# A change to a kernel

A Trainium2 kernel in Tile. Each change is traced through the code before it is run; then its result is given, and at the end why.

## The inputs

From the reference program:

~~~python
D_MODEL = 1024
BATCH = 1
SEQ = 512
DEPTH = 2
HEAD_DIM = 64
ROT_DIM = HEAD_DIM // 4
ROPE_THETA = 500000.0
NORM_EPS = 1e-6
D_FF = 2816
MOBA_HEADS = 8
MOBA_BLOCK = 256
MOBA_TOPK = 3
MOBA_Q_CHUNK = 64
MOBA_WIDTH = MOBA_HEADS * HEAD_DIM
GMLP_GROUPS = 8
GMLP_GROUP_DIM = 64
GMLP_CHUNK = 128
GMLP_WIDTH = GMLP_GROUPS * GMLP_GROUP_DIM
EVEN_IN = 3 * MOBA_WIDTH + 2 * GMLP_WIDTH
EVEN_OUT = MOBA_WIDTH + GMLP_WIDTH
DIFF_HEADS = 8
DIFF_QK_DIM = HEAD_DIM
DIFF_V_DIM = 2 * HEAD_DIM
DIFF_QK_WIDTH = DIFF_HEADS * 2 * DIFF_QK_DIM
DIFF_WIDTH = DIFF_HEADS * DIFF_V_DIM
ODD_IN = 2 * DIFF_QK_WIDTH + DIFF_WIDTH
DIFF_Q_BLOCK = 128
N_EVEN = (DEPTH + 1) // 2
N_ODD = DEPTH // 2
kernel_name = 'hybrid_moba_gmlp_diffattn_macaron'
_gather_blocks = jax.vmap(jax.vmap(lambda tab, idx: tab[idx]))
_drawn_inputs = setup_inputs
def setup_inputs(seed: int = 0) -> dict:
    key = jax.random.key(seed)
    ks = iter(jax.random.split(key, 32))
    nrm = lambda shape, scale: jax.random.normal(next(ks), shape, jnp.float32) * scale
    gain = lambda shape: 1.0 + nrm(shape, 0.02)
    return {
        'x': nrm((BATCH, SEQ, D_MODEL), 1.0),
        'ffn_pre_norm': gain((DEPTH, D_MODEL)),
        'ffn_pre_w_gate': nrm((DEPTH, D_MODEL, D_FF), D_MODEL ** -0.5),
        'ffn_pre_w_up': nrm((DEPTH, D_MODEL, D_FF), D_MODEL ** -0.5),
        'ffn_pre_w_down': nrm((DEPTH, D_FF, D_MODEL), D_FF ** -0.5),
        'mix_norm': gain((DEPTH, D_MODEL)),
        'ffn_post_norm': gain((DEPTH, D_MODEL)),
        'ffn_post_w_gate': nrm((DEPTH, D_MODEL, D_FF), D_MODEL ** -0.5),
        'ffn_post_w_up': nrm((DEPTH, D_MODEL, D_FF), D_MODEL ** -0.5),
        'ffn_post_w_down': nrm((DEPTH, D_FF, D_MODEL), D_FF ** -0.5),
        'even_w_in': nrm((N_EVEN, D_MODEL, EVEN_IN), D_MODEL ** -0.5),
        'even_w_out': nrm((N_EVEN, EVEN_OUT, D_MODEL), EVEN_OUT ** -0.5),
        'gmlp_ln_g': gain((N_EVEN, GMLP_GROUPS, GMLP_GROUP_DIM)),
        'gmlp_ln_b': nrm((N_EVEN, GMLP_GROUPS, GMLP_GROUP_DIM), 0.02),
        'gmlp_w_s': nrm((N_EVEN, GMLP_GROUPS, GMLP_CHUNK, GMLP_CHUNK), GMLP_CHUNK ** -0.5),
        'gmlp_b_s': 1.0 + nrm((N_EVEN, GMLP_GROUPS, GMLP_CHUNK), 0.02),
        'odd_w_in': nrm((N_ODD, D_MODEL, ODD_IN), D_MODEL ** -0.5),
        'odd_w_out': nrm((N_ODD, DIFF_WIDTH, D_MODEL), DIFF_WIDTH ** -0.5),
        'diff_lambda_q1': nrm((N_ODD, DIFF_QK_DIM), 0.1),
        'diff_lambda_k1': nrm((N_ODD, DIFF_QK_DIM), 0.1),
        'diff_lambda_q2': nrm((N_ODD, DIFF_QK_DIM), 0.1),
        'diff_lambda_k2': nrm((N_ODD, DIFF_QK_DIM), 0.1),
        'diff_subln_g': gain((N_ODD, DIFF_V_DIM)),
        'final_norm': gain((D_MODEL,)),
    }
def setup_inputs(seed=0):
    import zlib
    import numpy as np
    out = dict(_drawn_inputs(seed))
    spreads = {}
    factors = {'ffn_pre_norm': 4.38,
     'mix_norm': 2.799,
     'ffn_post_norm': 5.684,
     'gmlp_ln_g': 21.991,
     'gmlp_ln_b': 22.312,
     'gmlp_b_s': 6.495,
     'diff_lambda_q2': 2.931,
     'diff_subln_g': 56.296,
     'final_norm': 8.488}
    for name, (base, spread) in spreads.items():
        noise = np.random.default_rng([zlib.crc32(name.encode()), seed]).standard_normal(out[name].shape)
        drawn = base * np.exp(spread * noise) if base else spread * noise
        out[name] = __import__('jax').numpy.asarray(drawn.astype(out[name].dtype))
    for name, factor in factors.items():
        out[name] = (out[name] * factor).astype(out[name].dtype)
    return out
~~~

## The kernel

This version passes the check below.

~~~python
import math
from contextlib import ExitStack
import numpy as np
import concourse.bass as bass
import concourse.tile as tile
from concourse import mybir
from concourse.masks import make_identity
from concourse._compat import with_exitstack
F32 = mybir.dt.float32
F32R = mybir.dt.float32r
I32 = mybir.dt.int32
AF = mybir.ActivationFunctionType
OP = mybir.AluOpType
AX = mybir.AxisListType
P = 128
T = 512
D = 1024
KT = D // P
TT = T // P
FF = 2816
NF = FF // P
HF = NF // 2
EPS = 1e-6
BIG = 3.0e38
LAMBDA_INIT = 0.8 - 0.6 * math.exp(-0.3 * 1)
@with_exitstack
def trunk_kernel(ctx: ExitStack, tc: tile.TileContext, a, out):
    nc = tc.nc
    const = ctx.enter_context(tc.tile_pool(name="const", bufs=1))
    act = ctx.enter_context(tc.tile_pool(name="act", bufs=1))
    wp = ctx.enter_context(tc.tile_pool(name="wp", bufs=3))
    sm = ctx.enter_context(tc.tile_pool(name="sm", bufs=2))
    ps = ctx.enter_context(tc.tile_pool(name="ps", bufs=8, space=bass.MemoryType.PSUM))
    def bank(name):
        return ps.tile([P, 512], F32, name=name, tag="bank")
    BUFS = {"h": 23, "qk": 12, "tmp": 6, "row": 4}
    def t2k(tag, name, dt=F32):
        return act.tile([P, T], dt, name=name, tag=tag, bufs=BUFS[tag])
    def tmp(name, dt=F32):
        return t2k("tmp", name, dt)
    RAW, SPLIT, AHEAD = 3, 3, 2
    class Stream:
        def __init__(self):
            self.slots, self.chunks, self.pend = [], [], {}
            self.loaded, self.halves, self.cur = [], [], 0
        def add(self, srcs, fn):
            first = len(self.chunks)
            self.chunks += srcs
            self.slots.append((first, len(self.chunks), fn))
        def later(self, n, fn):
            self.pend.setdefault(self.cur + n, []).append(fn)
        def load_to(self, n):
            while len(self.loaded) < min(n, len(self.halves) + RAW, len(self.chunks)):
                src = self.chunks[len(self.loaded)]
                raw = wp.tile([P, src.shape[1]], F32, name="w_raw", tag="raw", bufs=RAW)
                nc.scalar.dma_start(raw, src)
                self.loaded.append(raw)
        def split_to(self, n):
            while len(self.halves) < min(n, len(self.chunks)):
                self.load_to(len(self.halves) + 1)
                raw = self.loaded[len(self.halves)]
                hi = wp.tile(raw.shape, F32R, name="w_hi", tag="whi", bufs=SPLIT)
                lo = wp.tile(raw.shape, F32R, name="w_lo", tag="wlo", bufs=SPLIT)
                nc.scalar.activation(hi, raw, AF.Copy)
                nc.vector.tensor_sub(lo, raw, hi.bitcast(F32))
                self.halves.append((hi, lo))
        def run(self):
            for i, (first, end, fn) in enumerate(self.slots):
                self.split_to(end)
                self.load_to(end + AHEAD)
                if i + 1 < len(self.slots):
                    self.split_to(self.slots[i + 1][1])
                self.step()
                fn(*self.halves[first:end])
            self.drain()
        def step(self):
            self.cur += 1
            for aux in self.pend.pop(self.cur, ()):
                aux()
        def drain(self):
            while self.pend:
                self.step()
    st = Stream()
    def mm3(o, sh, sl, mh, ml, first, last):
        nc.tensor.matmul(o, sh, mh, start=first, stop=False)
        nc.tensor.matmul(o, sh, ml, start=False, stop=False)
        nc.tensor.matmul(o, sl, mh, start=False, stop=last)
    x = [act.tile([P, T], F32, name=f"x{k}", tag=f"x{k}") for k in range(KT)]
    gains = const.tile([P, 7, KT], F32, name="gains")
    nc.scalar.dma_start(gains, a["gains"])
    ident = const.tile([P, P], F32, name="ident")
    make_identity(nc, ident)
    ones1 = const.tile([P, 1], F32, name="ones1")
    nc.vector.memset(ones1, 1.0)
    def rsqrt(dst, src, scale, n):
        v = sm.tile([P, n], F32, name="rs_v")
        nc.vector.tensor_scalar(v, src, scale, EPS, op0=OP.mult, op1=OP.add)
        h = sm.tile([P, n], I32, name="rs_h")
        nc.vector.tensor_scalar(h, v.bitcast(I32), 1, None, op0=OP.arith_shift_right)
        y = sm.tile([P, n], I32, name="rs_y")
        nc.vector.tensor_scalar(y, h, -1.0, float(0x5F3759DF), op0=OP.mult, op1=OP.add)
        y = y.bitcast(F32)
        for it in range(3):
            t = sm.tile([P, n], F32, name="rs_t")
            nc.vector.scalar_tensor_tensor(t, y, -0.5, y, op0=OP.mult, op1=OP.mult)
            nc.vector.tensor_mul(t, t, v)
            z = dst if it == 2 else sm.tile([P, n], F32, name="rs_z")
            nc.vector.scalar_tensor_tensor(z, t, 1.5, y, op0=OP.add, op1=OP.mult)
            y = z
    class Norm:
        def __init__(self, idx):
            self.idx = idx
            self.hi, self.lo = {}, {}
            self.acc = None
        def gain(self, k):
            return gains[:, self.idx, k:k + 1]
        def split(self, k):
            g = self.gain(k)
            hi = act.tile([P, T], F32R, name=f"xh{k}", tag=f"xh{k}")
            lo = act.tile([P, T], F32R, name=f"xl{k}", tag=f"xl{k}")
            nc.scalar.activation(hi, x[k], AF.Copy, scale=g)
            nc.vector.scalar_tensor_tensor(lo, x[k], g, hi.bitcast(F32), op0=OP.mult, op1=OP.subtract)
            self.hi[k], self.lo[k] = hi, lo
        def square(self, k, by_act=False):
            if k == KT - 1:
                self.sq = t2k("row", "sq")
                nc.scalar.activation(self.sq, x[k], AF.Square)
                return
            new = self.acc is None
            if new:
                self.acc = t2k("row", "acc")
            sq = self.acc if new else tmp("sq")
            if by_act:
                nc.scalar.activation(sq, x[k], AF.Square)
            else:
                nc.gpsimd.tensor_mul(sq, x[k], x[k])
            if not new:
                nc.gpsimd.tensor_add(self.acc, self.acc, sq)
        def feed(self, k):
            self.split(k)
            self.square(k)
        def sums(self):
            pc = bank("pc")
            for t in range(TT):
                s = slice(t * P, (t + 1) * P)
                nc.tensor.matmul(pc[:, t:t + 1], self.acc[:, s], ones1, start=True, stop=False)
                nc.tensor.matmul(pc[:, t:t + 1], self.sq[:, s], ones1, start=False, stop=True)
            self.col = sm.tile([P, TT], F32, name="rcol", bufs=2)
            rsqrt(self.col, pc[:, :TT], 1.0 / D, TT)
        def spread(self, keep_psum=False):
            self.row = bcast_row(self.col, "R", keep_psum)
        def finish_soon(self):
            st.later(1, self.sums)
            st.later(2, self.spread)
    def bcast_row(col, name, keep_psum=False):
        pr = bank("pr")
        for t in range(TT):
            nc.tensor.transpose(pr[:, t * P:(t + 1) * P], col[:, t:t + 1].to_broadcast([P, P]), ident)
        if keep_psum:
            return pr
        row = t2k("row", name)
        nc.scalar.activation(row, pr, AF.Copy)
        return row
    def split(src, name, tag):
        hi, lo = t2k(tag, name + "h", F32R), t2k(tag, name + "l", F32R)
        nc.scalar.activation(hi, src, AF.Copy)
        nc.vector.tensor_sub(lo, src, hi.bitcast(F32))
        return hi, lo
    def project(b, w, norm, ks=range(KT)):
        for k in ks:
            s = slice(k * P, (k + 1) * P)
            mm3(b, w[0][:, s], w[1][:, s], norm.hi[k], norm.lo[k], k == 0, k == KT - 1)
    def ffn(which, norm, feed):
        gu, wd = a[f"gu{which}"], a[f"wd{which}"]
        H = {}
        def product(f, pg, pu):
            g = tmp("g")
            nc.vector.tensor_mul(g, pg, norm.row)
            nc.scalar.activation(g, g, AF.Silu)
            u = tmp("u")
            nc.vector.tensor_mul(u, pu, norm.row)
            nc.vector.tensor_mul(u, u, g)
            H[f] = split(u, "h", "h")
        def first(wg, wu):
            norm.finish_soon()
            pg, pu = bank("pg"), bank("pu")
            for ks in (range(KT - 1), range(KT - 1, KT)):
                for b, w in ((pg, wg), (pu, wu)):
                    project(b, w, norm, ks)
            st.later(2, lambda: product(0, pg, pu))
        banks = {}
        def gate(f):
            def fn(w):
                banks[f] = bank("pg")
                project(banks[f], w, norm)
            return fn
        def up(f):
            def fn(w):
                b = bank("pu")
                project(b, w, norm)
                product(f, banks[f], b)
            return fn
        def down(half, d, f0, f1):
            def fn(w):
                if f0 == 0:
                    banks["y"] = bank("py")
                py = banks["y"]
                for f in range(f0, f1):
                    s = slice((f - f0) * P, (f - f0 + 1) * P)
                    h = H[half * HF + f]
                    mm3(py, w[0][:, s], w[1][:, s], h[0], h[1], f == 0, f == HF - 1)
                if f1 == HF:
                    nc.vector.scalar_tensor_tensor(x[d], py, 0.5, x[d], op0=OP.mult, op1=OP.add)
                    if half == 1:
                        feed(d)
            return fn
        for half in range(2):
            for f in range(half * HF, (half + 1) * HF):
                if f == 0:
                    st.add([gu[f, 0], gu[f, 1]], first)
                else:
                    st.add([gu[f, 0]], gate(f))
                    st.add([gu[f, 1]], up(f))
            for d in range(KT):
                for f0, f1 in ((0, 6), (6, HF)):
                    st.add([wd[half, d][:, f0 * P:f1 * P]], down(half, d, f0, f1))
    def out_proj(w, halves, hi, lo, feed):
        py = {}
        def mul(d, ws, ks):
            for k in ks:
                s = slice(((d % 2) * 4 + k % 4) * P, ((d % 2) * 4 + k % 4 + 1) * P)
                mm3(py[d], ws[0][:, s], ws[1][:, s], hi[k], lo[k],
                    k == halves[0][0], k == halves[1][-1])
        def done(d):
            nc.vector.tensor_add(x[d], py[d], x[d])
            feed(d)
        def begin(p):
            def fn(ws):
                for d in (2 * p, 2 * p + 1):
                    py[d] = bank("py")
                    mul(d, ws, halves[0])
            return fn
        def end(p):
            def fn(ws):
                for d in (2 * p, 2 * p + 1):
                    mul(d, ws, halves[1])
                    done(d)
            return fn
        def end_early(wa, wb):
            done_ks = {d: [] for d in range(4)}
            for k in halves[1]:
                for d in range(4):
                    if k in hi:
                        mul(d, (wa, wb)[d // 2], [k])
                        done_ks[d].append(k)
                st.step()
            st.drain()
            for d in range(4):
                mul(d, (wa, wb)[d // 2], [k for k in halves[1] if k not in done_ks[d]])
                done(d)
        st.add([w[0, 0]], begin(0))
        st.add([w[1, 0]], begin(1))
        st.add([w[0, 1], w[1, 1]], end_early)
        for p in (2, 3):
            st.add([w[p, 0]], begin(p))
            st.add([w[p, 1]], end(p))
    mask = const.tile([P, 512], F32, name="mask")
    nc.gpsimd.memset(mask, 0.0)
    nc.gpsimd.affine_select(mask[:, 384:], mask[:, 384:], pattern=[[-1, P]], compare_op=OP.is_ge,
                            fill=-BIG, base=0, channel_multiplier=1)
    NSW = 2
    swaps = []
    for i in range(NSW):
        t = const.tile([P, T], F32, name=f"swap{i}")
        nc.gpsimd.memset(t, 0.0)
        swaps.append(t)
    n_swap = [0]
    def rope_tables(norm):
        both = []
        for n in range(2):
            t = t2k("row", "rope")
            nc.scalar.dma_start(t, a["rope"][:, n])
            nc.gpsimd.tensor_mul(t, t, norm.row)
            both.append(t)
        return both
    def rotated(pq, tables):
        cr, sr = tables
        raw = tmp("raw")
        nc.scalar.activation(raw, pq, AF.Copy)
        sw = swaps[n_swap[0] % NSW]
        n_swap[0] += 1
        for h in (0, 64):
            nc.sync.dma_start(sw[h:h + 8], raw[h + 8:h + 16])
            nc.sync.dma_start(sw[h + 8:h + 16], raw[h:h + 8])
        q = tmp("q")
        nc.vector.tensor_mul(q, pq, cr)
        nc.gpsimd.tensor_mul(sw, sw, sr)
        nc.gpsimd.tensor_add(q, q, sw)
        hi, lo = tmp("qh", F32R), tmp("ql", F32R)
        nc.scalar.activation(hi, q, AF.Copy)
        nc.vector.tensor_sub(lo, q, hi.bitcast(F32))
        return hi, lo
    class Pair:
        def __init__(self):
            self.QS, self.KH, self.KL = [], [], []
        def q(self, b, tables):
            hi, lo = rotated(b, tables)
            for h in range(2):
                r = slice(h * 64, h * 64 + 64)
                t = t2k("qk", "qs", F32R)
                nc.sync.dma_start(t[0:64].bitcast(F32), hi[r].bitcast(F32))
                nc.sync.dma_start(t[64:128].bitcast(F32), lo[r].bitcast(F32))
                self.QS.append(t)
        def k(self, b, tables):
            hi, lo = rotated(b, tables)
            for h in range(2):
                r = slice(h * 64, h * 64 + 64)
                for src, lst in ((hi, self.KH), (lo, self.KL)):
                    t = t2k("qk", "ks", F32R)
                    nc.sync.dma_start(t[0:64].bitcast(F32), src[r].bitcast(F32))
                    nc.sync.dma_start(t[64:128].bitcast(F32), src[r].bitcast(F32))
                    lst.append(t)
        def scores(self, c, su, o, ebufs):
            nm = sm.tile([P, TT], F32, name="nm")
            es, ss = [], []
            for i in range(TT):
                n = P * (i + 1)
                nn = max(n, 256)
                if i < 2:
                    if i == 0:
                        b = bank("s")
                    s = b[:, i * 256:(i + 1) * 256]
                else:
                    s = bank("s")
                q = self.QS[c][:, i * P:(i + 1) * P]
                nc.tensor.matmul(s[:, :nn], q, self.KH[c][:, :nn], start=True, stop=False)
                nc.tensor.matmul(s[:, :nn], q, self.KL[c][:, :nn], start=False, stop=True)
                ss.append(s)
            for i in range(TT):
                n = P * (i + 1)
                e = act.tile([P, n], F32, name=f"e{i}", tag=f"e{i}", bufs=ebufs)
                nc.vector.tensor_tensor_reduce(e, ss[i][:, :n], mask[:, 512 - n:], -0.125, BIG,
                                               op0=OP.add, op1=OP.min, accum_out=nm[:, i:i + 1])
                nc.scalar.activation(e, e, AF.Exp, bias=nm[:, i:i + 1], scale=-1.0,
                                     accum_out=su[:, o + i:o + i + 1])
                es.append(e)
            return es
    def transposed(probs):
        out_, pts = [], []
        for j in range(TT):
            n = (TT - j) * P
            pt = pts[2][:, 256:] if j == 3 else bank("pt")
            for i in range(j, TT):
                nc.tensor.transpose(pt[:, (i - j) * P:(i - j + 1) * P], probs[i][:, j * P:(j + 1) * P], ident)
            pts.append(pt)
        for j in range(TT):
            n = (TT - j) * P
            pt = pts[j]
            hi = act.tile([P, n], F32 if j == TT - 1 else F32R, name=f"ph{j}", tag=f"ph{j}")
            nc.scalar.activation(hi, pt[:, :n], AF.Copy)
            lo = None
            if j < TT - 1:
                lo = act.tile([P, n], F32R, name=f"pl{j}", tag=f"pl{j}")
                nc.vector.tensor_sub(lo, pt[:, :n], hi.bitcast(F32))
            out_.append((hi, lo))
        return out_
    def attend(v, cols, pt):
        vh, vl, vw = v
        o = bank("o")
        for j in range(TT):
            hi, lo = pt[j]
            oo = o[:, j * P:]
            if j == TT - 1:
                nc.tensor.matmul(oo, vw[:, cols], hi, start=False, stop=True)
            else:
                mm3(oo, vh[j][:, cols], vl[j][:, cols], hi, lo, j == 0, False)
        return o
    def evac_value(t, b, c, vh, vl, vw):
        if t == TT - 1:
            nc.scalar.activation(vw, b, AF.Copy, scale=c)
        else:
            nc.scalar.activation(vh[t], b, AF.Copy, scale=c)
            nc.vector.scalar_tensor_tensor(vl[t], b, c, vh[t].bitcast(F32), op0=OP.mult, op1=OP.subtract)
    def project_tokens(w, norm, begin, evac):
        b = []
        def part(c):
            def fn(ws):
                if c == 0:
                    begin()
                    b.extend(bank("pv") for _ in range(TT))
                for e in range(2):
                    k = 2 * c + e
                    s = slice(e * 512, e * 512 + 512)
                    for t in range(TT):
                        r = slice(t * P, (t + 1) * P)
                        mm3(b[t], norm.hi[k][:, r], norm.lo[k][:, r], ws[0][:, s], ws[1][:, s],
                            k == 0, k == KT - 1)
                if c == 3:
                    evac(b)
            return fn
        for c in range(4):
            st.add([w[c]], part(c))
    def qk_slots(w, norm, tables, pair, hold, after):
        def fn(o):
            def go(ws):
                b = bank("pq")
                project(b, ws, norm)
                def evac():
                    (pair.q if o == 0 else pair.k)(b, tables())
                    if o == 1:
                        after()
                if hold:
                    st.later(hold - o, evac)
                else:
                    evac()
            return go
        st.add([w[0]], fn(0))
        st.add([w[1]], fn(1))
    def even_mixer(norm, feed):
        mh, ml = {}, {}
        box = {}
        wsh, wsl = [], []
        gh, gl, cen, u = {}, {}, {}, {}
        s2 = sm.tile([P, TT, 8], F32, name="ln_s2", bufs=1)
        rs = sm.tile([P, TT, 8], F32, name="ln_rs", bufs=1)
        def begin():
            norm.finish_soon()
            st.later(3, lambda: box.update(rope=rope_tables(norm)))
            for c in range(2):
                ws = tmp("ws")
                nc.scalar.dma_start(ws, a["ws"][:, c * T:(c + 1) * T])
                v = ws.rearrange("p (g t) -> p g t", t=P)
                nc.gpsimd.affine_select(v, v, pattern=[[0, 4], [1, P]], compare_op=OP.is_ge, fill=0.0,
                                        base=0, channel_multiplier=-1)
                hi, lo = split(ws, "ws", "qk")
                wsh.append(hi)
                wsl.append(lo)
            for n, src in (("lng", a["ln"][0]), ("lnb", a["ln"][1])):
                box[n] = act.tile([P, T], F32, name=n, tag="e3", bufs=EB)
                nc.scalar.dma_start(box[n], src)
            bs = act.tile([P, T], F32, name="bs", tag="e3", bufs=EB)
            nc.scalar.dma_start(bs, a["bs"])
            box["bs"] = bs.rearrange("p (m t) -> p m t", t=P)
        def by_group(g):
            return g.rearrange("p (g d) -> p g d", d=64)
        def evac_gate(b):
            for t in range(TT):
                g = t2k("qk", "gv")
                nc.scalar.activation(g, b[t], AF.Gelu_apprx_tanh, scale=norm.col[:, t:t + 1])
                cen[t] = g
            for t in range(TT):
                st.later(1 + t // 2, lambda t=t: center(t))
            st.later(3, finish_gate)
        def center(t):
            g = cen[t]
            mean = sm.tile([P, 8], F32, name="ln_m")
            nc.vector.tensor_reduce(mean, by_group(g), axis=AX.X, op=OP.add)
            nc.vector.tensor_scalar(mean, mean, 1.0 / 64, None, op0=OP.mult)
            nc.vector.tensor_tensor(by_group(g), by_group(g), mean[:, :, None].to_broadcast([P, 8, 64]),
                                    op=OP.subtract)
            sq = tmp("sq")
            nc.gpsimd.tensor_mul(sq, g, g)
            nc.vector.tensor_reduce(s2[:, t], by_group(sq), axis=AX.X, op=OP.add)
        def finish_gate():
            rsqrt(rs.rearrange("p t g -> p (t g)"), s2.rearrange("p t g -> p (t g)"), 1.0 / 64, TT * 8)
            for t in range(TT):
                g = cen[t]
                nc.vector.tensor_tensor(by_group(g), by_group(g),
                                        rs[:, t, :, None].to_broadcast([P, 8, 64]), op=OP.mult)
                nc.gpsimd.tensor_mul(g, g, box["lng"])
                nc.gpsimd.tensor_add(g, g, box["lnb"])
            st.later(1, lambda: [split_gate(t) for t in range(TT)])
        def split_gate(t):
            gh[t], gl[t] = split(cen[t], "g", "h")
        project_tokens(a["eg"], norm, begin, evac_gate)
        def unit(c):
            def fn(ws):
                b = bank("pu")
                project(b, ws, norm)
                w = t2k("qk", "u")
                nc.vector.tensor_mul(w, b, norm.row)
                nc.scalar.activation(w, w, AF.Gelu_apprx_tanh)
                u[c] = w
            return fn
        for c in range(4):
            st.add([a["eu"][c]], unit(c))
        def mix_group(m):
            s = slice(m * P, (m + 1) * P)
            mix = tmp("mix")
            mixv = mix.rearrange("p (n t) -> p n t", t=P)
            for nn in range(2):
                b = bank("mixp")
                for e in range(2):
                    n = 2 * nn + e
                    w = slice((m % 2) * 256, (m % 2 + 1) * 256)
                    mm3(b[:, e * 256:(e + 1) * 256], gh[n][:, s], gl[n][:, s],
                        wsh[m // 2][:, w], wsl[m // 2][:, w], True, True)
                bv = b.rearrange("p (n g t) -> p n g t", n=2, g=2)
                for h in range(2):
                    r = slice(h * 64, h * 64 + 64)
                    nc.vector.tensor_tensor(mixv[r, 2 * nn:2 * nn + 2], bv[r, :, h],
                                            box["bs"][r, m:m + 1, :].to_broadcast([64, 2, P]), op=OP.add)
            nc.vector.tensor_mul(mix, mix, u[m])
            mh[4 + m], ml[4 + m] = split(mix, "m", "h")
        def begin_values():
            for m in range(4):
                st.later(1 + m, lambda m=m: mix_group(m))
        def evac_values(b):
            vh = [t2k("h", "vh", F32R) for _ in range(TT - 1)]
            vl = [t2k("h", "vl", F32R) for _ in range(TT - 1)]
            vw = t2k("h", "vw")
            for t in range(TT):
                evac_value(t, b[t], norm.col[:, t:t + 1], vh, vl, vw)
            box["v"] = (vh, vl, vw)
        project_tokens(a["ev"], norm, begin_values, evac_values)
        def head(p, pair, h):
            keep = {}
            def s():
                keep["su"] = sm.tile([P, TT], F32, name="su")
                keep["e"] = pair.scores(h, keep["su"], 0, EB)
                su = keep["su"]
                nc.vector.reciprocal(su, su)
                for i, e in enumerate(keep["e"]):
                    nc.gpsimd.tensor_scalar(e, e, su[:, i:i + 1], 0.0, op0=OP.mult, op1=OP.add)
            def t():
                keep["pt"] = transposed(keep["e"])
            def o():
                o_ = attend(box["v"], slice(p * P, (p + 1) * P), keep["pt"])
                if h == 0:
                    mh[p], ml[p] = t2k("h", "mh", F32R), t2k("h", "ml", F32R)
                r = slice(h * 64, h * 64 + 64)
                nc.scalar.activation(mh[p][r], o_[r], AF.Copy)
                nc.vector.tensor_sub(ml[p][r], o_[r], mh[p][r].bitcast(F32))
            st.later(EV[0] + h, s)
            st.later(EV[1] + h, t)
            st.later(EV[2] + h, o)
        for p in range(4):
            pair = Pair()
            qk_slots(a["eqk"][p], norm, lambda: box["rope"], pair, 0,
                     lambda p=p, pair=pair: [head(p, pair, h) for h in range(2)])
        out_proj(a["eo"], ([4, 5, 6, 7], [0, 1, 2, 3]), mh, ml, feed)
    def odd_mixer(norm, feed):
        mh, ml = {}, {}
        box = {}
        def begin():
            norm.finish_soon()
            st.later(2, lambda: box.update(rope=rope_tables(norm)))
            lv = tmp("lv")[:, :256].rearrange("p (n d) -> p n d", d=64)
            nc.scalar.dma_start(lv, a["lam"])
            lp = tmp("lp")[:, :128].rearrange("p (n d) -> p n d", d=64)
            nc.vector.tensor_mul(lp, lv[:, 0:2], lv[:, 2:4])
            ld = sm.tile([P, 2], F32, name="ld", bufs=1)
            nc.vector.tensor_reduce(ld, lp, axis=AX.X, op=OP.add)
            nc.scalar.activation(ld, ld, AF.Exp)
            neg_lam = sm.tile([P, 1], F32, name="neg_lam", bufs=1)
            nc.vector.tensor_sub(neg_lam, ld[:, 1:2], ld[:, 0:1])
            nc.vector.tensor_scalar(neg_lam, neg_lam, -LAMBDA_INIT, None, op0=OP.add)
            sg = sm.tile([P, 1], F32, name="sg", bufs=1)
            nc.scalar.dma_start(sg, a["subg"])
            nc.vector.tensor_scalar(sg, sg, 1.0 - LAMBDA_INIT, None, op0=OP.mult)
            box["neg_lam"], box["sg"] = neg_lam, sg
        def head(h, pair):
            keep = {}
            def s0():
                keep["su"] = sm.tile([P, 2 * TT], F32, name="su2")
                keep["e0"] = pair.scores(0, keep["su"], 0, EB)
            def s1():
                su = keep["su"]
                e0, e1 = keep["e0"], pair.scores(1, su, TT, EB)
                nc.vector.reciprocal(su, su)
                nc.vector.tensor_scalar(su[:, TT:], su[:, TT:], box["neg_lam"], None, op0=OP.mult)
                for i in range(TT):
                    nc.gpsimd.tensor_scalar(e1[i], e1[i], su[:, TT + i:TT + i + 1], 0.0,
                                            op0=OP.mult, op1=OP.add)
                    nc.vector.scalar_tensor_tensor(e0[i], e0[i], su[:, i:i + 1], e1[i],
                                                   op0=OP.mult, op1=OP.add)
            def t():
                keep["pt"] = transposed(keep["e0"])
            def o():
                o_ = attend(box["v", h // 2], slice((h % 2) * P, (h % 2 + 1) * P), keep["pt"])
                keep["o"] = t2k("qk", "o")
                nc.scalar.activation(keep["o"], o_, AF.Copy)
                sq = tmp("sq")
                nc.gpsimd.tensor_mul(sq, keep["o"], keep["o"])
                keep["sq"] = sq
            def c():
                pc = bank("pc")
                for t in range(TT):
                    nc.tensor.matmul(pc[:, t:t + 1], keep["sq"][:, t * P:(t + 1) * P], ones1,
                                     start=True, stop=True)
                keep["col"] = sm.tile([P, TT], F32, name="ocol")
                rsqrt(keep["col"], pc[:, :TT], 1.0 / P, TT)
            def r():
                row = bcast_row(keep["col"], "orow", True)
                on = keep["o"]
                nc.vector.scalar_tensor_tensor(on, on, box["sg"], row, op0=OP.mult, op1=OP.mult)
                mh[h], ml[h] = split(on, "m", "h")
            for n, fn in zip(OD, (s0, s1, t, o, c, r)):
                st.later(n, fn)
        def values(p):
            def fn(wa, wb):
                b = [bank("pv"), bank("pv")]
                for t in range(TT):
                    r = slice(t * P, (t + 1) * P)
                    for k in range(KT):
                        w = (wa, wb)[k // 4]
                        s = slice((k % 4) * 256, (k % 4 + 1) * 256)
                        mm3(b[t // 2][:, (t % 2) * 256:(t % 2 + 1) * 256], norm.hi[k][:, r], norm.lo[k][:, r],
                            w[0][:, s], w[1][:, s], k == 0, k == KT - 1)
                halves = [t2k("h", "v", F32R).rearrange("p (n c) -> p n c", n=2) for _ in range(3)]
                vh = [halves[t][:, 0] for t in range(TT - 1)]
                vl = [halves[t][:, 1] for t in range(TT - 1)]
                vw = t2k("h", "vw")[:, :256]
                for t in range(TT):
                    evac_value(t, b[t // 2][:, (t % 2) * 256:(t % 2 + 1) * 256], norm.col[:, t:t + 1], vh, vl, vw)
                box["v", p] = (vh, vl, vw)
            st.add([a["ov"][p, 0], a["ov"][p, 1]], fn)
        for h in range(8):
            pair = Pair()
            if h == 0:
                n = len(st.slots)
                qk_slots(a["oqk"][h], norm, lambda: box["rope"], pair, 2,
                         lambda h=h, pair=pair: head(h, pair))
                first, end, fn = st.slots[n]
                st.slots[n] = (first, end, lambda ws, fn=fn: (begin(), fn(ws)))
            else:
                qk_slots(a["oqk"][h], norm, lambda: box["rope"], pair, 0,
                         lambda h=h, pair=pair: head(h, pair))
            if h % 2 == 1:
                values(h // 2)
        out_proj(a["oo"], ([0, 1, 2, 3], [4, 5, 6, 7]), mh, ml, feed)
    EB = 3
    EV = (2, 3, 4)
    OD = (2, 3, 4, 5, 6, 7)
    norms = [Norm(i) for i in range(7)]
    for layer in range(2):
        n = norms[3 * layer:3 * layer + 4]
        ffn(2 * layer, n[0], n[1].feed)
        (even_mixer if layer == 0 else odd_mixer)(n[1], n[2].feed)
        if layer == 0:
            ffn(1, n[2], n[3].feed)
    last = norms[6]
    def last_feed(k):
        last.square(k)
        if k < KT - 1:
            nc.scalar.activation(x[k], x[k], AF.Copy, scale=last.gain(k))
    ffn(3, norms[5], last_feed)
    with tc.manual_schedule():
        st.load_to(2)
        for k in range(KT):
            nc.sync.dma_start(x[k], a["xT"][k])
        st.split_to(1)
        for k in range(KT):
            norms[0].split(k)
            if k == 0:
                st.split_to(2)
        for k in range(KT):
            norms[0].square(k, by_act=k % 2 == 1)
        st.run()
        last.sums()
        last.spread(True)
        for n, k in enumerate((0, 4, 1, 5, 2, 6, 3, 7)):
            y = t2k("h", "y")
            if k == KT - 1:
                nc.vector.scalar_tensor_tensor(y, x[k], last.gain(k), last.row, op0=OP.mult, op1=OP.mult)
            else:
                nc.vector.tensor_mul(y, x[k], last.row)
            (nc.sync, nc.scalar)[n % 2].dma_start(out[k], y)
def _stationary(w):
    n = w.shape[1] // P
    return w.reshape(KT, P, n, P).transpose(2, 1, 0, 3).reshape(n, P, KT * P)
def _two(w0, w1):
    return np.stack([_stationary(w0), _stationary(w1)], 1)
def _moving(w):
    return w.reshape(4, 2, P, 512).transpose(0, 2, 1, 3).reshape(4, P, 1024)
def _pairs(w):
    return w.reshape(2, 4, P, 4, 256).transpose(3, 0, 2, 1, 4).reshape(4, 2, P, 1024)
def _out(w, order):
    v = w.reshape(2, 4, P, 4, 2, P).transpose(3, 0, 2, 4, 1, 5).reshape(4, 2, P, 1024)
    return v[:, order]
def _down(w):
    return w.reshape(2, HF, P, KT, P).transpose(0, 3, 2, 1, 4).reshape(2, KT, P, HF * P)
def _rope():
    f32 = np.float32
    inv = (f32(1.0) / (f32(500000.0) ** (np.arange(0, 16, 2, dtype=f32) / f32(16)))).astype(f32)
    ang = (np.arange(T, dtype=f32)[:, None] * inv[None, :]).astype(f32)
    c, s = np.cos(ang).astype(f32).T, np.sin(ang).astype(f32).T
    cos, sin = np.ones((P, T), f32), np.zeros((P, T), f32)
    for h in (0, 64):
        cos[h:h + 8], cos[h + 8:h + 16] = c, c
        sin[h:h + 8], sin[h + 8:h + 16] = -s, s
    return np.stack([cos, sin], 1)
def kernel(**inputs):
    import concourse.bacc as _bacc
    from concourse.bass_utils import run_bass_kernel_spmd as _run
    i = {k: np.asarray(v) for k, v in inputs.items()}
    a = {"xT": i["x"][0].T.reshape(KT, P, T)}
    for which, (layer, name) in enumerate(((0, "pre"), (0, "post"), (1, "pre"), (1, "post"))):
        a[f"gu{which}"] = _two(i[f"ffn_{name}_w_gate"][layer], i[f"ffn_{name}_w_up"][layer])
        a[f"wd{which}"] = _down(i[f"ffn_{name}_w_down"][layer])
    norms = [i["ffn_pre_norm"][0], i["mix_norm"][0], i["ffn_post_norm"][0],
             i["ffn_pre_norm"][1], i["mix_norm"][1], i["ffn_post_norm"][1], i["final_norm"]]
    a["gains"] = np.stack([n.reshape(KT, P).T for n in norms], 1)
    a["rope"] = _rope()
    we = i["even_w_in"][0]
    a["eqk"] = _two(we[:, :512], we[:, 512:1024])
    a["ev"] = _moving(we[:, 1024:1536])
    a["eu"] = _stationary(we[:, 1536:2048])
    a["eg"] = _moving(we[:, 2048:2560])
    a["eo"] = _out(i["even_w_out"][0], [1, 0])
    a["ln"] = np.stack([np.broadcast_to(i[f"gmlp_ln_{n}"][0].reshape(1, 512), (P, 512)) for n in "gb"])
    a["bs"] = np.repeat(i["gmlp_b_s"][0].reshape(4, 2, P).transpose(1, 0, 2).reshape(2, T), 64, axis=0)
    a["ws"] = i["gmlp_w_s"][0].transpose(2, 0, 1).reshape(P, 8 * P)
    wo = i["odd_w_in"][0]
    a["oqk"] = _two(wo[:, :1024], wo[:, 1024:2048])
    a["ov"] = _pairs(wo[:, 2048:])
    a["oo"] = _out(i["odd_w_out"][0], [0, 1])
    a["lam"] = np.broadcast_to(np.stack([i["diff_lambda_q1"][0], i["diff_lambda_q2"][0],
                                         i["diff_lambda_k1"][0], i["diff_lambda_k2"][0]])[None], (P, 4, 64))
    a["subg"] = i["diff_subln_g"][0][:, None]
    nc = _bacc.Bacc("TRN2", target_bir_lowering=False, num_devices=1)
    arrays, aps = {}, {}
    for name, v in a.items():
        v = np.ascontiguousarray(v)
        arrays[f"in_{name}"] = v
        aps[name] = nc.dram_tensor(f"in_{name}", v.shape, mybir.dt.from_np(v.dtype), kind="ExternalInput").ap()
    out = nc.dram_tensor("out", (KT, P, T), F32, kind="ExternalOutput").ap()
    with tile.TileContext(nc) as tc:
        trunk_kernel(tc, aps, out)
    r = _run(nc, [arrays], core_ids=[0])
    y = r.results[0]["out"]
    return np.ascontiguousarray(y.reshape(D, T).T)[None]
~~~

## The check

Each version is built for the chip and then run in the instruction-level simulator with its race detector on. The run must end, and the outputs must be finite and agree with the reference within bounds. A version can fail by a data race, a semaphore race, a deadlock, NaN or inf, wrong values, a read of memory that it has not written, or a refusal by the build. The simulator fills memory that was never written with NaN and refuses most reads of bytes that still belong to an earlier tile. Tile gives a tile its slot at its first write; tiles of one tag take their slots in the order in which the code first writes them, while other ready work may be reordered; a deadlock over slots is found when the kernel is built.

## Change 1, to the kernel above

~~~diff
--- before.py
+++ after.py
@@ -42,7 +42,7 @@
     class Stream:
         def __init__(self):
             self.slots, self.chunks, self.pend = [], [], {}
-            self.loaded, self.halves, self.cur = [], [], 0
+            self.loaded, self.halves, self.cur, self.mids = [], [], 0, []
         def add(self, srcs, fn):
             first = len(self.chunks)
             self.chunks += srcs
@@ -75,10 +75,11 @@
             self.drain()
         def step(self):
             self.cur += 1
-            for aux in self.pend.pop(self.cur, ()):
+            mids, self.mids = self.mids, []
+            for aux in self.pend.pop(self.cur, []) + mids:
                 aux()
         def drain(self):
-            while self.pend:
+            while self.pend or self.mids:
                 self.step()
     st = Stream()
     def mm3(o, sh, sl, mh, ml, first, last):
@@ -283,7 +284,7 @@
             nc.gpsimd.tensor_mul(t, t, norm.row)
             both.append(t)
         return both
-    def rotated(pq, tables):
+    def rotated(pq, tables, place):
         cr, sr = tables
         raw = tmp("raw")
         nc.scalar.activation(raw, pq, AF.Copy)
@@ -296,23 +297,23 @@
         nc.vector.tensor_mul(q, pq, cr)
         nc.gpsimd.tensor_mul(sw, sw, sr)
         nc.gpsimd.tensor_add(q, q, sw)
-        hi, lo = tmp("qh", F32R), tmp("ql", F32R)
-        nc.scalar.activation(hi, q, AF.Copy)
-        nc.vector.tensor_sub(lo, q, hi.bitcast(F32))
-        return hi, lo
+        def finish():
+            hi, lo = tmp("qh", F32R), tmp("ql", F32R)
+            nc.scalar.activation(hi, q, AF.Copy)
+            nc.vector.tensor_sub(lo, q, hi.bitcast(F32))
+            place(hi, lo)
+        st.mids.append(finish)
     class Pair:
         def __init__(self):
             self.QS, self.KH, self.KL = [], [], []
-        def q(self, b, tables):
-            hi, lo = rotated(b, tables)
+        def q(self, hi, lo):
             for h in range(2):
                 r = slice(h * 64, h * 64 + 64)
                 t = t2k("qk", "qs", F32R)
                 nc.sync.dma_start(t[0:64].bitcast(F32), hi[r].bitcast(F32))
                 nc.sync.dma_start(t[64:128].bitcast(F32), lo[r].bitcast(F32))
                 self.QS.append(t)
-        def k(self, b, tables):
-            hi, lo = rotated(b, tables)
+        def k(self, hi, lo):
             for h in range(2):
                 r = slice(h * 64, h * 64 + 64)
                 for src, lst in ((hi, self.KH), (lo, self.KL)):
@@ -406,7 +407,7 @@
                 b = bank("pq")
                 project(b, ws, norm)
                 def evac():
-                    (pair.q if o == 0 else pair.k)(b, tables())
+                    rotated(b, tables(), pair.q if o == 0 else pair.k)
                     if o == 1:
                         after()
                 if hold:
@@ -527,10 +528,13 @@
             def o():
                 o_ = attend(box["v"], slice(p * P, (p + 1) * P), keep["pt"])
                 if h == 0:
-                    mh[p], ml[p] = t2k("h", "mh", F32R), t2k("h", "ml", F32R)
+                    box["m", p] = (t2k("h", "mh", F32R), t2k("h", "ml", F32R))
+                hi, lo = box["m", p]
                 r = slice(h * 64, h * 64 + 64)
-                nc.scalar.activation(mh[p][r], o_[r], AF.Copy)
-                nc.vector.tensor_sub(ml[p][r], o_[r], mh[p][r].bitcast(F32))
+                nc.scalar.activation(hi[r], o_[r], AF.Copy)
+                nc.vector.tensor_sub(lo[r], o_[r], hi[r].bitcast(F32))
+                if h == 1:
+                    mh[p], ml[p] = hi, lo
             st.later(EV[0] + h, s)
             st.later(EV[1] + h, t)
             st.later(EV[2] + h, o)
@@ -630,8 +634,8 @@
                 values(h // 2)
         out_proj(a["oo"], ([0, 1, 2, 3], [4, 5, 6, 7]), mh, ml, feed)
     EB = 3
-    EV = (2, 3, 4)
-    OD = (2, 3, 4, 5, 6, 7)
+    EV = (3, 5, 6)
+    OD = (3, 4, 6, 7, 8, 9)
     norms = [Norm(i) for i in range(7)]
     for layer in range(2):
         n = norms[3 * layer:3 * layer + 4]
~~~

### Trace

1. The diff, in order.
   - `Stream.__init__` adds the list `self.mids`.
   - `step` takes the old `mids`, then runs `self.pend.pop(self.cur, []) + mids`. `drain` also loops on `self.mids`.
   - `rotated` gains `place`. Its "tmp" tiles qh and ql, and the split, move into `finish`, appended to `st.mids`.
   - `Pair.q` and `Pair.k` now take hi and lo, and still fill "qk" tiles by sync DMAs.
   - The even `o()` holds its tiles in `box["m", p]` and publishes `mh[p], ml[p]` only at h == 1.
   - EV becomes (3, 5, 6) and OD (3, 4, 6, 7, 8, 9). Lifetimes of e0..e3, "qk", "tmp", "h", su2 and ocol shift.

2. Does each `finish` run once, and before its reader? `mids, self.mids = self.mids, []` comes first, so a `finish` appended in slot n or in the pending work of step n runs in step n+1, after that step's pending work. A normal k slot at step a gives K tiles at a+1, and `s` comes at a+3. Head 0 of the odd mixer has hold 2: q later(2) from 1 and k later(1) from 2 both land on 3. The finishes run at 4 in order q0, k0, then q1 from slot 3. `after()` runs at 3, so `s0` is at 6. QS and KH exist before `self.QS[c]`. Closed.

3. What does `finish` capture? It uses `q` and `place`, locals of one call. `pq`, `raw`, `sw`, `cr` and `sr` are all consumed inside `rotated`. The pq bank and the rope rows therefore live no longer than before. The engines in `finish` are ACT and DVE on SBUF, with the same operands. Legal.

4. Can "tmp" (6 slots) block? The worst place is odd step 3: q0, qk and q1 remain live; the three raw tiles end within `rotated`. At step 4 qh0 and ql0 make 5 live, then q0 ends; qhk and qlk reach 6 even if the qh0/ql0 DMAs have not finished, and those DMAs are already issued and depend on nothing later. In the steady state there is one q, the `sq` living from `o` to `c`, and raw/q or qh/ql: at most about 4. `mix`, with one q at most, fits as well. Every wait is on work earlier in the code. Closed.

5. Does "qk" (12 slots) overflow in the even mixer? Number the pair slots q0@1, k0@2, up to k3@8. The u and ws tiles end with `mix_group(3)`, in the pending work of step 1, before QS0 at 2.
   - K0 comes at 3, QS1 at 4.
   - At 5 pending `s` p0h0 ends 3 tiles, then K1 makes 3 + 6 = 9.
   - At 6 p0h1 ends the other 3, then QS2 makes 8.
   - At 7 p1h0 ends 3, then K2 gives 9 again.
   The last pair repeats this. Closed.

6. "qk" in the odd mixer, slots q0@1, k0@2, q1@3, k1@4, v@5, q2@6, k2@7, q3@8, k3@9, v@10, and so on. Does the longer wait reach 13?
   - Step 4: QS0, K0, QS1 = 8. Step 5: K1 = 12, exactly full.
   - Step 6: `s0` of head 0 ends 3. Step 7: `s1` ends 3, `s0` of head 1 ends 3, then QS2.
   - Step 8: `s1` of head 1 runs before K2; 6 remain.
   - Step 10: o0 is written (9 live with head 2 and QS3), `s0` of head 2 ends 3, then K3 gives 10.
   - Step 11: o1 gives 11 before `s1` of head 2 ends 3.
   - Step 15: head 4's `s0` ends 3, leaving 3 + QS5 2 + K5 4 + o2 = 10.
   - Step 20: head 6's 3, head 7's 6 and o4 = 10.
   The peak is 12 of 12, with no extra writer. Closed.

7. Do e tiles (EB = 3) survive the extra step before `t`? Even: `s` p0h0 at 5 and p0h1 at 6; at 7 `t` p0h0 was added earlier than `s` p1h0 and runs first. At most 2 or 3. Odd: step 8 has e0 of head 0, e0 of head 1 and e1 of head 1, which is 3; `t` of head 0 comes at 9, and e1 ends inside `s1`. At 13 `t` of head 2 was added at 7 and precedes `s1` of head 3, added at 9; step 18 likewise. lng, lnb and bs in tag e3 are finished by pair step 1. Closed.

8. ph and pl have one slot each. Even step 8: `o` p0h0 is added before `t` p0h1. Step 9: `o` p0h1 was added at 2, `t` p1h0 at 4. Odd step 10: o0 (added at 3) precedes t1 (added at 4). Each reader precedes the next writer. ocol overlaps by one step of its 2 slots; su2 spans s0..s1, at most two at once. Closed.

9. "h" (23). Even: 8 mix halves, 7 value tiles and 8 mh/ml total exactly 23 when `o` p3h0 allocates at 14; gh and gl ended at `mix_group(3)`. Renaming to `box["m", p]` adds no tile. Odd: at step 21 `r` of head 4 gives 10 beside values 2 and 3 (8) = 18; at 26, 14 + 4 = 18. Closed. Values also precede use: slots 5, 10, 15, 20 against `o` at 10, 14, 19, 24.

10. Does `end_early` read a half-filled mh? Even, at step 11: mh[0] was published at 9, so k = 0 multiplies. At 12, mh[1] (published at 11). At 13, mh[2] (13). At 14, `o` p3h0 has written only rows 0..63, but `mh[p], ml[p] = hi, lo` waits for h == 1, so k = 3 is skipped. The next `st.step()` is 15 and publishes it; the last loop multiplies k = 3 with `stop`. Both row halves are written before that read. Odd: r4 at 21, r5 at 23, r6 at 26, r7 at 28. `end_early` at 23 takes 4 and 5, skips 6 at 25 and 7 at 26, drains to 28, then multiplies 6 and 7. Each k is counted once, with k = 7 last. `begin` needs heads 0..3, and r3 is at 18 < 21. Closed.

11. PSUM banks: py holds 4 during the drain; `scores` needs 3, `transposed` 3, `attend` 1, each evacuated in its own function. 7 of 8. Accumulation in py is not disturbed, since the Trainium skill's PSUM page makes a first matmul's clear local to its bank. Closed.

12. Swap buffers: the DMAs and multiplies stay in `rotated`, so their alternation is unchanged, and `finish` never touches `sw`. The qs and ks DMAs follow the split's writes through tile dependencies. Closed.

13. Weighing: the riskiest new accesses are the "qk" fill of exactly 12 at odd step 5, closed by `s0` and `s1` running before further allocations, and the half-written mh[3], closed by `if h == 1:`. No fault was found; the forecast is a pass.

Verdict before the run: it passes the check (chance of passing: 88 in 100).

### Result

The version passed the check.

## Why change 1 passed

A near version read memory that it had not written, or went out of bounds:

~~~text
RuntimeError: Attempt to read data for sbuf tensor mh_4306 (id: 703) accessed memory that's potentially conflicting with
  - gh_2972 (line 38, id: 474)
~~~

From that version to this one:

~~~diff
--- before.py
+++ after.py
@@ -529,8 +529,11 @@
                 o_ = attend(box["v"], slice(p * P, (p + 1) * P), keep["pt"])
                 if h == 0:
-                    mh[p], ml[p] = t2k("h", "mh", F32R), t2k("h", "ml", F32R)
+                    box["m", p] = (t2k("h", "mh", F32R), t2k("h", "ml", F32R))
+                hi, lo = box["m", p]
                 r = slice(h * 64, h * 64 + 64)
-                nc.scalar.activation(mh[p][r], o_[r], AF.Copy)
-                nc.vector.tensor_sub(ml[p][r], o_[r], mh[p][r].bitcast(F32))
+                nc.scalar.activation(hi[r], o_[r], AF.Copy)
+                nc.vector.tensor_sub(lo[r], o_[r], hi[r].bitcast(F32))
+                if h == 1:
+                    mh[p], ml[p] = hi, lo
             st.later(EV[0] + h, s)
             st.later(EV[1] + h, t)
~~~

The place most likely to break is `end_early` in the even mixer. Counting the q and k slots as steps 1 to 8, pair 3's k slot is step 8, so `EV = (3, 5, 6)` puts its `o()` at 14 for h == 0 and at 15 for h == 1. `end_early` is slot 11 and steps once per k, so it reaches k = 3 at 14, between the two calls. `if k in hi` tests only for a key.

In the near version h == 0 set `mh[p], ml[p]` at once, so k = 3 was multiplied with rows 0 to 63 written. The matmul reads all 128 rows, and rows 64 to 127 still belonged to an earlier tile of tag "h". The message names exactly that: a read of `mh_4306` conflicting with `gh_2972`; `gh` is an earlier user of that tag.

Here the tiles wait in `box["m", p]`, and `if h == 1:` publishes them only when both halves are written. k = 3 is skipped at 14, step 15 completes it, and the final list multiplies it. The old `EV = (2, 3, 4)` ended pair 3 at 13, before k = 3, which protected the early publication. The rule is from the code and the message.

The trace in hindsight. The forecast was right. Step 10 decided it: "has written only rows 0..63, but `mh[p], ml[p] = hi, lo` waits for h == 1", and the near version's message confirms that danger. The recount gives the same values: a "qk" peak of 12 of 12 at odd step 5, 8 + 7 + 8 = 23 "h" tiles, r7 at 28, and seven of eight banks in the drain. The pass settles, for the build and simulator, the doubts over those full pools and the delayed `finish`; behaviour on a chip was not run. No step rests on left-out lines.

To carry over. When a change delays the calls that fill a tile in parts, and a consumer tests only whether its name is in a table, recount which step the consumer reaches between the parts and check that the name is published after the last one.
